# V projection reworked to run one token tile per unit over a pair of weight slots, with attention steps moved earlier in the unit loop on ScalarE and VectorE

A Trainium2 kernel in raw Bass, reviewed for correctness before it was run.

## The reference

~~~python
import jax, jax.numpy as jnp
from jax import lax
import numpy as np
D_MODEL = 1024
BATCH = 1
SEQ = 256
DEPTH = 1
CONV_WIDTH = 512
CONV_KERNEL = 3
N_HEADS = 8
HEAD_DIM = 64
ATTN_WIDTH = N_HEADS * HEAD_DIM
MOBA_BLOCK = 256
MOBA_TOPK = 3
QUERY_CHUNK = 32
N_GROUPS = 4
EXPERTS_PER_GROUP = 8
N_EXPERTS = N_GROUPS * EXPERTS_PER_GROUP
EXPERT_TOPK = 2
D_EXPERT = 256
LN_EPS = 1e-5
IN_COLS = 3 * CONV_WIDTH + 3 * ATTN_WIDTH + 2 * D_MODEL
SPLITS = [CONV_WIDTH, 2 * CONV_WIDTH, 3 * CONV_WIDTH,
          3 * CONV_WIDTH + ATTN_WIDTH, 3 * CONV_WIDTH + 2 * ATTN_WIDTH,
          3 * CONV_WIDTH + 3 * ATTN_WIDTH, 3 * CONV_WIDTH + 3 * ATTN_WIDTH + D_MODEL]
kernel_name = 'hybrid_conv_moba_hmoe'
def layer_norm(x, g, b):
    xf = x.astype(jnp.float32)
    mu = jnp.mean(xf, axis=-1, keepdims=True)
    var = jnp.mean(jnp.square(xf - mu), axis=-1, keepdims=True)
    return ((xf - mu) * lax.rsqrt(var + LN_EPS) * g + b).astype(x.dtype)
def causal_depthwise_conv(u, w):
    return lax.conv_general_dilated(
        u, w[:, None, :].astype(u.dtype), window_strides=(1,),
        padding=[(CONV_KERNEL - 1, 0)], dimension_numbers=('NWC', 'WIO', 'NWC'),
        feature_group_count=u.shape[-1])
def alibi_slopes():
    return jnp.asarray(2.0 ** (-8.0 * np.arange(1, N_HEADS + 1) / N_HEADS), jnp.float32)
def moba_attention(q, k, v, slopes):
    nb_, h_, s_, hd = q.shape
    s_pad = -(-s_ // MOBA_BLOCK) * MOBA_BLOCK
    pad = ((0, 0), (0, 0), (0, s_pad - s_), (0, 0))
    nblk = s_pad // MOBA_BLOCK
    kb = jnp.pad(k, pad).reshape(nb_, h_, nblk, MOBA_BLOCK, hd)
    vb = jnp.pad(v, pad).reshape(nb_, h_, nblk, MOBA_BLOCK, hd)
    kmean = jnp.mean(kb, axis=3)
    topk = min(MOBA_TOPK, nblk)
    n_chunks = s_ // QUERY_CHUNK
    qc = q.reshape(nb_, h_, n_chunks, QUERY_CHUNK, hd).transpose(2, 0, 1, 3, 4)
    scale = HEAD_DIM ** -0.5
    bidx = jnp.arange(nb_)[:, None, None, None]
    hidx = jnp.arange(h_)[None, :, None, None]
    offs = jnp.arange(MOBA_BLOCK)
    blk_ids = jnp.arange(nblk)
    def chunk_step(args):
        ci, qi = args
        t = ci * QUERY_CHUNK + jnp.arange(QUERY_CHUNK)
        own = (ci * QUERY_CHUNK) // MOBA_BLOCK
        gate = jnp.einsum('bhqd,bhnd->bhqn', qi, kmean).astype(jnp.float32)
        gate = jnp.where(blk_ids < own, gate, -jnp.inf)
        _, sel = lax.top_k(gate, topk)
        sel_valid = sel < own
        k_sel = kb[bidx, hidx, sel]
        v_sel = vb[bidx, hidx, sel]
        pos_past = sel[..., None] * MOBA_BLOCK + offs
        s_past = jnp.einsum('bhqd,bhqnkd->bhqnk', qi, k_sel).astype(jnp.float32) * scale
        s_past = s_past - slopes[:, None, None, None] * (t[:, None, None] - pos_past)
        s_past = jnp.where(sel_valid[..., None], s_past, -jnp.inf)
        k_own = lax.dynamic_slice_in_dim(kb, own, 1, axis=2)[:, :, 0]
        v_own = lax.dynamic_slice_in_dim(vb, own, 1, axis=2)[:, :, 0]
        pos_own = own * MOBA_BLOCK + offs
        s_own = jnp.einsum('bhqd,bhkd->bhqk', qi, k_own).astype(jnp.float32) * scale
        s_own = s_own - slopes[:, None, None] * (t[:, None] - pos_own)
        s_own = jnp.where(pos_own <= t[:, None], s_own, -jnp.inf)
        scores = jnp.concatenate(
            [s_past.reshape(nb_, h_, QUERY_CHUNK, topk * MOBA_BLOCK), s_own], axis=-1)
        p = jax.nn.softmax(scores, axis=-1).astype(v.dtype)
        p_past = p[..., :topk * MOBA_BLOCK].reshape(nb_, h_, QUERY_CHUNK, topk, MOBA_BLOCK)
        p_own = p[..., topk * MOBA_BLOCK:]
        return (jnp.einsum('bhqnk,bhqnkd->bhqd', p_past, v_sel)
                + jnp.einsum('bhqk,bhkd->bhqd', p_own, v_own))
    out = lax.map(chunk_step, (jnp.arange(n_chunks), qc))
    return out.transpose(1, 2, 0, 3, 4).reshape(nb_, h_, s_, hd)
def hybrid_mixer(x, w_in, conv_w, w_out_conv, w_out_attn, w_o, slopes):
    nb_, s_, _ = x.shape
    proj = jnp.einsum('bsd,dc->bsc', x, w_in)
    c_b, c_c, c_x, q, k, v, g_a, g_b = jnp.split(proj, SPLITS, axis=-1)
    y_conv = jnp.einsum('bsc,cd->bsd', c_b * causal_depthwise_conv(c_c * c_x, conv_w), w_out_conv)
    heads = lambda z: z.reshape(nb_, s_, N_HEADS, HEAD_DIM).transpose(0, 2, 1, 3)
    o = moba_attention(heads(q), heads(k), heads(v), slopes)
    o = o.transpose(0, 2, 1, 3).reshape(nb_, s_, ATTN_WIDTH)
    y_attn = jnp.einsum('bsc,cd->bsd', o, w_out_attn)
    y = jax.nn.sigmoid(g_a) * y_conv + jax.nn.sigmoid(g_b) * y_attn
    return jnp.einsum('bsd,de->bse', y, w_o)
def hierarchical_moe(x, w_router_group, w_router_expert, w_gate, w_up, w_down):
    nb_, s_, d_ = x.shape
    xt = x.reshape(-1, d_)
    g_prob = jax.nn.softmax((xt @ w_router_group).astype(jnp.float32), axis=-1)
    g_top_p, g_top = lax.top_k(g_prob, 1)
    e_logits = (xt @ w_router_expert).astype(jnp.float32).reshape(-1, N_GROUPS, EXPERTS_PER_GROUP)
    e_in_group = jnp.take_along_axis(e_logits, g_top[:, :, None], axis=1)[:, 0]
    e_top_logit, e_top = lax.top_k(e_in_group, EXPERT_TOPK)
    gate = g_top_p * jax.nn.softmax(e_top_logit, axis=-1)
    expert_id = g_top * EXPERTS_PER_GROUP + e_top
    combine = jnp.sum(jax.nn.one_hot(expert_id, N_EXPERTS, dtype=jnp.float32)
                      * gate[..., None], axis=1)
    h = (jax.nn.silu(jnp.einsum('td,edf->tef', xt, w_gate))
         * jnp.einsum('td,edf->tef', xt, w_up)
         * combine[..., None].astype(x.dtype))
    return jnp.einsum('tef,efd->td', h, w_down).reshape(nb_, s_, d_)
def setup_inputs(seed: int = 0) -> dict:
    key = jax.random.key(seed)
    ks = jax.random.split(key, 16)
    beta = (8.0 * DEPTH) ** -0.25
    nrm = lambda k, shape, sc: jax.random.normal(k, shape, jnp.float32) * sc
    ones = lambda n: jnp.ones((n,), jnp.float32)
    col_scale = jnp.concatenate([
        ones(CONV_WIDTH), ones(CONV_WIDTH), beta * ones(CONV_WIDTH),
        ones(ATTN_WIDTH), ones(ATTN_WIDTH), beta * ones(ATTN_WIDTH), ones(2 * D_MODEL)])
    return {
        'x': nrm(ks[0], (BATCH, SEQ, D_MODEL), 1.0),
        'w_in': nrm(ks[1], (DEPTH, D_MODEL, IN_COLS), D_MODEL ** -0.5) * col_scale,
        'conv_w': nrm(ks[2], (DEPTH, CONV_KERNEL, CONV_WIDTH), CONV_KERNEL ** -0.5),
        'w_out_conv': nrm(ks[3], (DEPTH, CONV_WIDTH, D_MODEL), beta * CONV_WIDTH ** -0.5),
        'w_out_attn': nrm(ks[4], (DEPTH, ATTN_WIDTH, D_MODEL), beta * ATTN_WIDTH ** -0.5),
        'w_o': nrm(ks[5], (DEPTH, D_MODEL, D_MODEL), beta * D_MODEL ** -0.5),
        'ln1_g': 1.0 + nrm(ks[6], (DEPTH, D_MODEL), 0.02),
        'ln1_b': nrm(ks[7], (DEPTH, D_MODEL), 0.02),
        'w_router_group': nrm(ks[8], (DEPTH, D_MODEL, N_GROUPS), D_MODEL ** -0.5),
        'w_router_expert': nrm(ks[9], (DEPTH, D_MODEL, N_EXPERTS), D_MODEL ** -0.5),
        'w_gate': nrm(ks[10], (DEPTH, N_EXPERTS, D_MODEL, D_EXPERT), beta * D_MODEL ** -0.5),
        'w_up': nrm(ks[11], (DEPTH, N_EXPERTS, D_MODEL, D_EXPERT), beta * D_MODEL ** -0.5),
        'w_down': nrm(ks[12], (DEPTH, N_EXPERTS, D_EXPERT, D_MODEL), beta * D_EXPERT ** -0.5),
        'ln2_g': 1.0 + nrm(ks[13], (DEPTH, D_MODEL), 0.02),
        'ln2_b': nrm(ks[14], (DEPTH, D_MODEL), 0.02),
    }
def reference(x, w_in, conv_w, w_out_conv, w_out_attn, w_o, ln1_g, ln1_b,
              w_router_group, w_router_expert, w_gate, w_up, w_down, ln2_g, ln2_b):
    alpha = (2.0 * DEPTH) ** 0.25
    slopes = alibi_slopes()
    for l in range(DEPTH):
        mix = hybrid_mixer(x, w_in[l], conv_w[l], w_out_conv[l], w_out_attn[l], w_o[l], slopes)
        x = layer_norm(alpha * x + mix, ln1_g[l], ln1_b[l])
        ffn = hierarchical_moe(x, w_router_group[l], w_router_expert[l], w_gate[l], w_up[l], w_down[l])
        x = layer_norm(alpha * x + ffn, ln2_g[l], ln2_b[l])
    return x
_drawn_inputs = setup_inputs
def setup_inputs(seed=0):
    import zlib
    import numpy as np
    out = dict(_drawn_inputs(seed))
    spreads = {}
    factors = {'ln1_b': 2.755, 'ln2_g': 7.51, 'ln2_b': 7.873, 'ln1_g': 2.675}
    for name, (base, spread) in spreads.items():
        noise = np.random.default_rng([zlib.crc32(name.encode()), seed]).standard_normal(out[name].shape)
        drawn = base * np.exp(spread * noise) if base else spread * noise
        out[name] = __import__('jax').numpy.asarray(drawn.astype(out[name].dtype))
    for name, factor in factors.items():
        out[name] = (out[name] * factor).astype(out[name].dtype)
    return out
~~~

## The kernel before

This version passed the check below.

Parts that the change does not touch are left out, as marked.

~~~python
import numpy as np
import concourse.bass as bass
from concourse import mybir
from contextlib import ExitStack
F32 = mybir.dt.float32
F32R = mybir.dt.float32r
BF16 = mybir.dt.bfloat16
I32 = mybir.dt.int32
ALU = mybir.AluOpType
ACT = mybir.ActivationFunctionType
AX = mybir.AxisListType
P = 128
SEQ, DM = 256, 1024
TT = SEQ // P
KC = DM // P
CW, AW = 512, 512
CC = CW // P
NH, HD = 8, 64
NG, EPG, DE = 4, 8, 256
NE = NG * EPG
FC = DE // P
QE = 4
NQ = NE // QE
SLOTS = P // QE
NL = NG + NE
EPS = 1e-5
ALPHA = 2.0 ** 0.25
SCALE = HD ** -0.5
MASKED = -1e30
MAX_ROUNDS = NQ + TT * SEQ // SLOTS
N_CONSTS = 10
N_SMALL = 16 * 7
FAR = 1e6
COL_B, COL_C, COL_X, COL_Q, COL_K, COL_V = (CW * i for i in range(6))
COL_GA = 3 * CW + 3 * AW
COL_GB = COL_GA + DM
GRP = 2 * P
NRAW, NSPL = 2, 4
HALF = 512
def hybrid_block(nc, x, w_in, conv_w, w_out_conv, w_out_attn, w_o, ln1_g, ln1_b,
# ... lines 41 to 56 left out
    with ctx:
        def sb(name, shape, dt=F32, where=ctx):
            return where.enter_context(nc.sbuf_tensor(name, shape, dt))
        def sem(name):
            return ctx.enter_context(nc.semaphore(name))
# ... lines 62 to 92 left out
        kT = sb("kT", [P, CC, SEQ], where=dn_scope)
        vv = sb("vv", [P, TT, AW], where=dn_scope)
        dist = sb("dist", [P, 3, P], where=dn_scope)
        sc = sb("sc", [P, 2, 3, P], where=dn_scope)
# ... lines 97 to 106 left out
        mix_scope = ExitStack()
        xh = sb("xh", [P, KC, SEQ], F32R, mix_scope)
        xl = sb("xl", [P, KC, SEQ], F32R, mix_scope)
        raw = sb("raw", [P, NRAW, KC * GRP], where=mix_scope)
        wh = sb("wh", [P, NSPL, KC * P], F32R, mix_scope)
        wl = sb("wl", [P, NSPL, KC * P], F32R, mix_scope)
        zh = sb("zh", [P, CC, SEQ], F32R, mix_scope)
        zl = sb("zl", [P, CC, SEQ], F32R, mix_scope)
# ... lines 115 to 133 left out
        bank = [ctx.enter_context(nc.psum_tensor(f"bank{i}", [P, HALF], F32)) for i in range(8)]
# ... lines 135 to 150 left out
        hi_done = sem("hi_done")
        lo_done = sem("lo_done")
        unit_done = sem("unit_done")
        evac_a = sem("evac_a")
        evac_v = sem("evac_v")
        score_ps = sem("score_ps")
# ... lines 157 to 210 left out
        NA = len(phase_a)
        PB = NA + len(lead)
        JP = KC // 2
        START = {"q": COL_Q, "k": COL_K, "v": COL_V, "cc": COL_C, "cx": COL_X, "cb": COL_B,
# ... lines 215 to 218 left out
        UNITS = 2 * len(sequence)
        U0 = 2 * PB
        UPJ = 8
        UA = 12
        assert U0 % NSPL == 0 and PB % NRAW == 0 and UPJ % NSPL == 0
        def unit(n):
            return sequence[n // 2][0], 2 * sequence[n // 2][1] + n % 2
# ... lines 226 to 231 left out
        def _(sp):
            def load_pair(slot, kind, idx):
                s = raw_in[slot]
                dst = raw[:, slot, :].rearrange("p (k c) -> p k c", k=KC)
                if kind in START:
                    for k in (0, KC // 2):
                        sp.dma_start(dst[:, k:k + KC // 2, :],
                                     win_v[:, k:k + KC // 2, bass.ds(idx * GRP + START[kind], GRP)]
                                     ).then_inc(s, 16)
                elif kind == "ca":
                    sp.dma_start(dst[:, 0:CC, :], wc_v[:, :, bass.ds(idx * GRP, GRP)]).then_inc(s, 16)
                    sp.dma_start(dst[:, CC:KC, :], wa_v[:, :, bass.ds(idx * GRP, GRP)]).then_inc(s, 16)
                else:
                    for i in range(2):
                        sp.dma_start(dst[:, :, i * P:(i + 1) * P],
                                     wo_v[:, bass.ds(idx * 2 + i, 1), :].rearrange(
                                         "p a (k c) -> p (a k) c", k=KC)).then_inc(s, 16)
            def load_gu(h, q, experts):
                for e in experts:
                    for c, src in ((0, wg_v), (DE, wu_v)):
                        sp.dma_start(gu[h][:, e, :, c:c + DE],
                                     src[:, bass.ds(q * QE + e, 1), :, :]).then_inc(gu_in[h], 16)
            def load_dn(q):
                for h in range(2):
# ... lines 256 to 262 left out
            for n in range(PB):
                if n >= NRAW:
                    sp.wait_ge(lo_done, 2 * (n - NRAW + 1))
                load_pair(n % NRAW, *sequence[n])
                if n == 1:
                    for dst, src in ((wr[:, :, 0:NG], wrg_v), (wr[:, :, NG:NL], wre_v),
                                     (gcol[:, :], gcol_v), (bcol[:, :], bcol_v),
                                     (convw[:, :, 0], convw_v[:, :, 0]), (convw[:, :, 1], convw_v[:, :, 1]),
                                     (convw[:, :, 2], convw_v[:, :, 2])):
                        sp.dma_start(dst, src, allow_slow_non_contiguous=True).then_inc(small_in, 16)
                for _ in range(0 if n < NRAW else 2 if n % 3 == 0 else 1):
                    if ahead:
                        e, c, k = ahead.pop(0)
                        ks = slice(k * KC // 2, (k + 1) * KC // 2)
                        sp.dma_start(gu0[:, e, ks, c * DE:(c + 1) * DE],
                                     (wg_v, wu_v)[c][:, e, ks, :]).then_inc(gu_in[0], 16)
            assert not ahead
            with sp.Fori(0, JP - 1) as j:
                for i, (kind, idx) in enumerate((("ca", j), ("ga", j + 1), ("gb", j + 1), ("wo", j))):
                    sp.wait_ge(lo_done, UPJ * j + 2 * (PB + i - NRAW + 1))
                    load_pair((PB + i) % NRAW, kind, idx)
            for n in range(len(sequence) - 2, len(sequence)):
                sp.wait_ge(lo_done, 2 * (n - NRAW + 1))
                load_pair(n % NRAW, *sequence[n])
            sp.wait_ge(pv_ps, CC)
# ... lines 288 to 304 left out
            for t in range(TT):
                for h in range(2):
                    cols = slice(h * HALF, (h + 1) * HALF)
                    sp.wait_ge(x1_done, TT + 2 * t + h + 1)
                    sp.dma_start(out_v[:, t, cols], x1[:, t, cols]).then_inc(out_done, 16)
# ... lines 310 to 348 left out
                else:
                    pool.wait_ge(x1_done, TT)
                pool.dma_start(lng[:, :], g[0:1, :].broadcast_to([P, DM])).then_inc(ln_in, 16)
                pool.dma_start(lnb[:, :], b[0:1, :].broadcast_to([P, DM])).then_inc(ln_in, 16)
                for t in range(TT):
                    pool.wait_ge(moment_done, TT * n + t + 1)
                    pool.tensor_tensor(rstd[:, t:t + 1], moments[:, t, 1:2], half_neg[:, 0:1],
                                       ALU.pow).then_inc(rstd_done, 1)
        @block.scalar
        def _(act):
            def high(n, j=None):
                pair, s, more = n // 2, n % NSPL, 0 if j is None else j
                if n % 2 == 0:
                    act.wait_ge(raw_in[pair % NRAW], more * 16 * UPJ // NRAW + 32 * (pair // NRAW + 1))
                if n >= NSPL:
                    act.wait_ge(unit_done, more * UPJ + n - NSPL + 1)
                act.activation(wh[:, s, :].rearrange("p (k c) -> p k c", k=KC),
                               raw[:, pair % NRAW, :].rearrange("p (k c) -> p k c", k=KC)
                               [:, :, n % 2 * P:(n % 2 + 1) * P], ACT.Copy).then_inc(hi_done, 1)
            def attention(i):
                c = i // 3
                if i % 3 == 0 and 1 <= c <= CC:
                    for j in range(2):
                        act.wait_ge(pT_ps, 2 * (c - 1) + j + 1)
                        if c >= 2:
                            act.wait_ge(pv_ps, c - 1)
                        act.activation(pT[:, j, :, :],
                                       bank[2 + j][:, 0:3 * P].rearrange("p (b q) -> p b q", b=3),
                                       ACT.Copy).then_inc(pT_done, 1)
                if i % 3 == 0 and c < CC:
                    for j in range(2):
                        act.wait_ge(nmax_done, 2 * c + j + 1)
                        act.activation(sc[:, j, 0, :], sc[:, j, 0, :], ACT.Exp, bias=nmax[:, j, 0:1],
                                       accum_out=rsum[:, j, 0:1])
                        act.activation(sc[:, j, 1:3, :], sc[:, j, 1:3, :], ACT.Exp,
                                       bias=nmax[:, j, 1:2], accum_out=rsum[:, j, 1:2]
                                       ).then_inc(exp_done, 1)
                if i % 3 == 2 and 1 <= c <= CC:
                    act.wait_ge(pv_ps, c)
                    act.activation(oh[:, c - 1, :], bank[6 + (c - 1) % 2][:, 0:SEQ],
                                   ACT.Copy).then_inc(oh_done, 1)
            for b in range(KC // 2):
                act.wait_ge(xT_ps, b + 1)
                act.activation(xh[:, 2 * b:2 * b + 2, :],
                               bank[b][:, :].rearrange("p (k s) -> p k s", k=2),
                               ACT.Copy).then_inc(xh_done, 1)
            for n in range(NSPL):
                high(n)
            for n in range(U0):
                kind, c = unit(n)
                src = bank[4 + n % 2][:, 0:SEQ]
                if kind in ("q", "k", "v", "cc"):
                    act.wait_ge(unit_done, n + 1)
                if kind == "q":
                    act.activation(qT[:, c, :], src, ACT.Copy, scale=SCALE).then_inc(evac_a, 1)
                elif kind == "k":
                    act.activation(kT[:, c, :], src, ACT.Copy).then_inc(evac_a, 1)
                elif kind == "v":
                    act.activation(vv[:, :, c * P:(c + 1) * P],
                                   src.rearrange("p (t c) -> p t c", t=TT), ACT.Copy).then_inc(evac_a, 1)
                elif kind == "cc":
                    if c >= 2:
                        act.wait_ge(evac_v, evacuated(n - 4)[1])
                    act.activation(cc_t[:, c % 2, :], src, ACT.Copy).then_inc(evac_a, 1)
                high(n + NSPL)
                if kind == "cb":
                    act.wait_ge(z_done, c + 1)
                    act.activation(zh[:, c, :], z_t[:, :], ACT.Copy).then_inc(zh_done, 1)
                if n >= UA:
                    attention(n - UA)
            def gates():
                for m in range(2):
                    act.activation(sig[:, m, :], bank[4 + m][:, :], ACT.Sigmoid).then_inc(sig_done, 1)
            def y_high(j, m):
                act.wait_ge(y_done, 2 * j + m + 1)
                act.activation(yh[:, m, :], yt[:, m, :], ACT.Copy).then_inc(yh_done, 1)
            act.wait_ge(unit_done, U0)
            gates()
            with act.Fori(0, JP - 1) as j:
                for i in range(UPJ):
                    high(U0 + i + NSPL, j)
                    if i in (1, 2):
                        y_high(j, i - 1)
                    if i == 5:
                        act.wait_ge(unit_done, UPJ * j + U0 + 6)
                        gates()
            for m in range(2):
                y_high(JP - 1, m)
            for t in range(TT):
                act.wait_ge(shift_done, t + 1)
                for h in range(2):
                    act.activation(x1[:, t, h * HALF:(h + 1) * HALF], bank[2 * t + h][:, :],
                                   ACT.Identity, scale=rstd[:, t:t + 1],
                                   bias=shift[:, t:t + 1]).then_inc(norm_done, 1)
            for t in range(TT):
                for g in range(2):
                    b = 4 + 2 * t + g
                    act.wait_ge(x1T_ps, b - 3)
                    act.activation(x1T[:, g * KC // 2:(g + 1) * KC // 2, t * P:(t + 1) * P],
                                   bank[b][:, :].rearrange("p (k s) -> p k s", s=P),
                                   ACT.Copy).then_inc(bank_free[b], 1)
            act.wait_ge(gexp_in, 1)
            act.activation(e_out, e_in, ACT.Exp).then_inc(gexp_done, 1)
            act.wait_ge(rounds_done, 1)
            with act.Fori(0, act.value_load(bounds[0:1, NQ:NQ + 1], min_val=NQ, max_val=MAX_ROUNDS)) as c:
                act.wait_ge(xg_ps, 2 * c + 1)
                act.activation(xg[:, 0:KC // 2, :], bank[4][:, :].rearrange("p (k s) -> p k s", s=P),
                               ACT.Copy).then_inc(xg_a, 1)
                act.wait_ge(put_ps, c + 1)
                act.activation(put[:, :], bank[7][:, SEQ:2 * SEQ], ACT.Copy).then_inc(put_done, 1)
                act.wait_ge(gu_ps, c + 1)
                act.activation(sg[:, :], bank[6][:, 0:DE], ACT.Sigmoid).then_inc(sg_done, 1)
                act.wait_ge(hT_ps, c + 1)
                act.activation(hT[:, :, :], bank[7][:, 0:SEQ].rearrange("p (j s) -> p j s", j=FC),
                               ACT.Copy).then_inc(bank_free[7], 1)
                act.wait_ge(y_ps, 2 * c + 1)
                act.activation(ys[:, 0:HALF], bank[4][:, :], ACT.Copy).then_inc(bank_free[4], 1)
        @block.vector
        def _(dve):
            linked = [0]
            def link(ins):
# ... lines 470 to 472 left out
            def low(n, j=None):
                pair, s, more = n // 2, n % NSPL, 0 if j is None else j
                dve.wait_ge(hi_done, more * UPJ + n + 1)
                dve.tensor_tensor(wl[:, s, :].rearrange("p (k c) -> p k c", k=KC),
                                  raw[:, pair % NRAW, :].rearrange("p (k c) -> p k c", k=KC)
                                  [:, :, n % 2 * P:(n % 2 + 1) * P],
                                  wh[:, s, :].bitcast(F32).rearrange("p (k c) -> p k c", k=KC),
                                  ALU.subtract).then_inc(lo_done, 1)
            def attention(i):
                c = i // 3
                if i % 3 == 0 and c < CC:
                    for j in range(2):
                        dve.wait_ge(score_ps, 2 * c + j + 1)
                        if c >= 1:
                            dve.wait_ge(pT_ps, 2 * c)
                        dve.scalar_tensor_tensor(
                            sc[:, j, :, :], dist[:, :, :], float(2.0 ** (-8.0 * (2 * c + j + 1) / NH)),
                            bank[j][:, 0:3 * P].rearrange("p (b k) -> p b k", b=3),
                            ALU.mult, ALU.add).then_inc(score_sb, 1)
                    for j in range(2):
                        dve.wait_ge(score_sb, 2 * c + j + 1)
                        dve.tensor_reduce(nmax[:, j, 0:1], sc[:, j, 0, :], AX.X, ALU.max, negate=True)
                        dve.tensor_reduce(nmax[:, j, 1:2], sc[:, j, 1:3, :], AX.XY, ALU.max,
                                          negate=True).then_inc(nmax_done, 1)
                if i % 3 == 1 and c < CC:
                    dve.wait_ge(exp_done, 2 * c + 2)
                    link(dve.reciprocal(rinv[:, :, :], rsum[:, :, :]))
                    for j in range(2):
                        dve.tensor_scalar(sc[:, j, 0, :], sc[:, j, 0, :], rinv[:, j, 0:1], None, ALU.mult)
                        dve.tensor_scalar(sc[:, j, 1:3, :], sc[:, j, 1:3, :], rinv[:, j, 1:2], None,
                                          ALU.mult).then_inc(prob_done, 1)
                if i % 3 == 2 and 1 <= c <= CC:
                    dve.wait_ge(oh_done, c)
                    dve.tensor_tensor(ol[:, c - 1, :], bank[6 + (c - 1) % 2][:, 0:SEQ],
                                      oh[:, c - 1, :].bitcast(F32), ALU.subtract).then_inc(ol_done, 1)
            link(dve.memset(u_t[:, :, 0:2], 0.0))
            for b in range(KC // 2):
                dve.wait_ge(xh_done, b + 1)
                dve.tensor_tensor(xl[:, 2 * b:2 * b + 2, :],
                                  bank[b][:, :].rearrange("p (k s) -> p k s", k=2),
                                  xh[:, 2 * b:2 * b + 2, :].bitcast(F32),
                                  ALU.subtract).then_inc(xl_done, 1)
            for n in range(NSPL):
                low(n)
            dve.wait_ge(consts, N_CONSTS)
            dve.wait_ge(small_in, N_SMALL)
            gb, bb = (v[:, :].unsqueeze(2).to_broadcast([P, KC, NL]) for v in (gcol, bcol))
            link(dve.tensor_tensor(wrb[:, :, :], wr[:, :, :], bb, ALU.mult))
            dve.tensor_tensor(wr[:, :, :], wr[:, :, :], gb, ALU.mult).then_inc(wrb_done, 1)
            for n in range(U0):
                kind, c = unit(n)
                src = bank[4 + n % 2][:, 0:SEQ]
                u, cv = u_t[:, c % 2, :], cv_t[:, c % 2, :]
                if kind == "cx":
                    dve.wait_ge(unit_done, n + 1)
                    dve.wait_ge(evac_a, evacuated(n - 2)[1])
                    dve.tensor_tensor(u[:, 2:], src, cc_t[:, c % 2, :], ALU.mult).then_inc(evac_v, 1)
                if kind == "cb":
                    dve.wait_ge(unit_done, n + 1)
                    dve.tensor_tensor(z_t[:, :], src, cv, ALU.mult).then_inc(evac_v, 1)
                    dve.wait_ge(evac_v, evacuated(n)[1])
                    dve.engine_nop().then_inc(z_done, 1)
                low(n + NSPL)
                if kind == "cx":
                    dve.wait_ge(evac_v, evacuated(n)[1])
                    link(dve.tensor_scalar(cv, u[:, 2:], convw[:, c, 2:3], None, ALU.mult))
                    link(dve.scalar_tensor_tensor(cv, u[:, 1:1 + SEQ], convw[:, c, 1:2], cv,
                                                  ALU.mult, ALU.add))
                    link(dve.scalar_tensor_tensor(cv, u[:, 0:SEQ], convw[:, c, 0:1], cv,
                                                  ALU.mult, ALU.add))
                if kind == "cb":
                    dve.wait_ge(zh_done, c + 1)
                    dve.tensor_tensor(zl[:, c, :], z_t[:, :], zh[:, c, :].bitcast(F32),
                                      ALU.subtract).then_inc(zl_done, 1)
                    dve.wait_ge(zl_done, c + 1)
                if n == 2:
                    dve.wait_ge(bias_ps, 1)
                    dve.tensor_copy(rbias[:, :], bank[6][:, 0:NL]).then_inc(bias_read, 1)
                if n >= UA:
                    attention(n - UA)
            def y_chunk(j, m):
                dve.wait_ge(unit_done, UPJ * j + U0 + m + 1)
                dve.wait_ge(sig_done, 2 * j + m + 1)
                dve.tensor_tensor(sig[:, m, :], sig[:, m, :], bank[6 + m][:, :],
                                  ALU.mult).then_inc(y_link, 1)
                dve.wait_ge(y_link, 2 * j + m + 1)
                dve.tensor_tensor(yt[:, m, :], sig[:, m, 0:SEQ], sig[:, m, SEQ:2 * SEQ],
                                  ALU.add).then_inc(y_done, 1)
            def y_low(j, m):
                dve.wait_ge(yh_done, 2 * j + m + 1)
                dve.tensor_tensor(yl[:, m, :], yt[:, m, :], yh[:, m, :].bitcast(F32),
                                  ALU.subtract).then_inc(yl_done, 1)
            with dve.Fori(0, JP - 1) as j:
                for i in range(UPJ):
                    if i < 2:
                        y_chunk(j, i)
                    low(U0 + i + NSPL, j)
                    if i in (2, 3):
                        y_low(j, i - 2)
            for m in range(2):
                y_chunk(JP - 1, m)
            for m in range(2):
                y_low(JP - 1, m)
            def variance(t):
                link(dve.bn_aggr(moments[:, t, :], stats[:, t, :, :]))
                dve.tensor_scalar(moments[:, t, 1:2], moments[:, t, 1:2], EPS, None,
                                  ALU.add).then_inc(moment_done, 1)
            for t in range(TT):
                dve.wait_ge(acc_done, t + 1)
                dve.bn_stats(stats[:, t, 0, :], bank[2 * t][:, :])
                link(dve.bn_stats(stats[:, t, 1, :], bank[2 * t + 1][:, :]))
                variance(t)
            for t in range(TT):
                dve.wait_ge(rstd_done, t + 1)
                dve.scalar_tensor_tensor(shift[:, t:t + 1], moments[:, t, 0:1], -1.0, rstd[:, t:t + 1],
                                         ALU.mult, ALU.mult).then_inc(shift_done, 1)
            dve.wait_ge(ln_in, 32)
            for t in range(TT):
                dve.wait_ge(x1T_ps, 2 * t + 2)
                link(dve.tensor_tensor(x1[:, t, :], x1[:, t, :], lng[:, :], ALU.mult))
                dve.tensor_tensor(x1[:, t, :], x1[:, t, :], lnb[:, :], ALU.add).then_inc(x1_done, 1)
            def over(v, n):
                return v.unsqueeze(2).to_broadcast([P, TT, n])
            def first_max(v, key, n, top, eq, hot, scratch):
                link(dve.tensor_reduce(top, v, AX.X, ALU.max))
                for t in range(TT):
                    ins = dve.scalar_tensor_tensor(eq[:, t, :], v[:, t, :], top[:, t:t + 1], key,
                                                   ALU.is_ge, ALU.mult)
                link(ins)
                link(dve.tensor_reduce(scratch, eq, AX.X, ALU.max))
                link(dve.tensor_tensor(hot, eq, over(scratch, n), ALU.is_equal))
# ... lines 604 to 684 left out
            for t in range(TT):
                for h in range(2):
                    cols = slice(h * HALF, (h + 1) * HALF)
                    ins = dve.scalar_tensor_tensor(x1[:, t, cols], bank[2 * t + h][:, :], moments[:, t, 0:1],
                                                   lng[:, cols], ALU.subtract, ALU.mult)
                link(ins)
                dve.wait_ge(rstd_done, TT + t + 1)
                for h in range(2):
                    cols = slice(h * HALF, (h + 1) * HALF)
                    dve.scalar_tensor_tensor(x1[:, t, cols], x1[:, t, cols], rstd[:, t:t + 1],
                                             lnb[:, cols], ALU.mult, ALU.add).then_inc(x1_done, 1)
        @block.tensor
        def _(pe):
            def low_words(n):
                s = n % NSPL
                return (wh[:, s, :].rearrange("p (k c) -> p k c", k=KC),
                        wl[:, s, :].rearrange("p (k c) -> p k c", k=KC))
            def product(dst, n, ks, high_in, low_in):
                h, l = low_words(n)
                for i, k in enumerate(ks):
                    for w, v in ((h, high_in), (h, low_in), (l, high_in)):
                        mm = pe.matmul(dst, w[:, k, :], v[:, i, :], start=(i == 0 and w is h and v is high_in),
                                       stop=(i == len(ks) - 1 and w is l))
                return mm
            def seed(signal):
                for t in range(TT):
                    for h in range(2):
                        mm = pe.matmul(bank[2 * t + h][:, :], alpha_i[:, :], x1[:, t, h * HALF:(h + 1) * HALF],
                                       start=True, stop=True, skip_group_check=True)
                        if signal:
                            mm.then_inc(added, 1)
            def attention(i):
                c = i // 3
                if i % 3 == 0 and 1 <= c <= CC:
                    d = c - 1
                    if d >= 1:
                        pe.wait_ge(pT_done, 2 * d)
                    for j in range(2):
# ... lines 723 to 725 left out
                        mm.then_inc(pT_ps, 1)
                if i % 3 == 0 and c < CC:
                    if c >= 1:
                        pe.wait_ge(score_sb, 2 * c)
                    for j in range(2):
                        hp = slice(HD * j, HD * (j + 1))
                        pe.matmul(bank[j][:, 0:P], qT[hp, c, 0:P], kT[hp, c, 0:P], start=True, stop=True)
                    for j in range(2):
                        hp = slice(HD * j, HD * (j + 1))
                        pe.matmul(bank[j][:, P:3 * P], qT[hp, c, P:SEQ], kT[hp, c, :],
                                  start=True, stop=True).then_inc(score_ps, 1)
                if i % 3 == 2 and 1 <= c <= CC:
                    d = c - 1
                    pe.wait_ge(pT_done, 2 * d + 2)
                    if d >= 2:
                        pe.wait_ge(ol_done, d - 1)
                    if d == 0:
                        pe.wait_ge(bias_read, 1)
                    for b, keys in ((0, slice(0, 2)), (1, slice(2, 3))):
                        for j in range(2):
                            dst = bank[6 + d % 2][HD * j:HD * (j + 1), b * P:SEQ]
                            cols = slice((2 * d + j) * HD, (2 * d + j + 1) * HD)
                            mm = pe.matmul(dst, vv[:, b, cols],
                                           pT[:, j, keys, :].rearrange("p b q -> p (b q)"),
                                           start=(b == 0), stop=(b == 1), skip_group_check=True)
                    mm.then_inc(pv_ps, 1)
            pe.wait_ge(ident_done, 1)
            pe.wait_ge(x_in, 16 * TT)
            for b in range(KC // 2):
                for k in (2 * b, 2 * b + 1):
                    for t in range(TT):
                        mm = pe.transpose(bank[b][:, (k % 2) * SEQ + t * P:(k % 2) * SEQ + (t + 1) * P],
                                          x1[:, t, k::KC], ident[:, :])
                mm.then_inc(xT_ps, 1)
            pe.wait_ge(xl_done, KC // 2)
            for n in range(U0):
                kind, c = unit(n)
                if n >= UA:
                    if n == UA:
                        pe.wait_ge(evac_a, UA)
                    attention(n - UA)
                if n == 2:
                    pe.wait_ge(wrb_done, 1)
                    for k in range(KC):
                        mm = pe.matmul(bank[6][:, 0:NL], ones[:, :], wrb[:, k, :],
                                       start=(k == 0), stop=(k == KC - 1))
                    mm.then_inc(bias_ps, 1)
                if n == U0 - 1:
                    pe.wait_ge(consts, N_CONSTS)
                    pe.wait_ge(score_sb, NH)
                    pe.wait_ge(pT_done, NH)
                    seed(False)
                pe.wait_ge(lo_done, n + 1)
                if n < 2 * NA:
                    if n >= 2:
                        on_act, count = evacuated(n - 2)
                        pe.wait_ge(evac_a if on_act else evac_v, count)
                    dst = bank[4 + n % 2][:, 0:SEQ]
                else:
                    on_act, count = evacuated(2 * NA - 1 - (n == 2 * NA))
                    if c < 2 and kind == "ga":
                        pe.wait_ge(evac_a if on_act else evac_v, count)
                    half = 0 if kind == "ga" else 1
                    dst = bank[4 + n % 2][:, half * SEQ:(half + 1) * SEQ]
                if kind == "v":
                    h, l = low_words(n)
                    for t in range(TT):
                        for k in range(KC):
                            for v, w in ((xh, h), (xh, l), (xl, h)):
                                mm = pe.matmul(dst[:, t * P:(t + 1) * P], v[:, k, t * P:(t + 1) * P],
                                               w[:, k, :], start=(k == 0 and v is xh and w is h),
                                               stop=(k == KC - 1 and v is xl))
                else:
                    mm = product(dst, n, range(KC), xh, xl)
                mm.then_inc(unit_done, 1)
            def branches(j, m):
                pe.wait_ge(lo_done, UPJ * j + U0 + m + 1)
                product(bank[6 + m][:, 0:SEQ], U0 + m, range(CC), zh, zl)
                product(bank[6 + m][:, SEQ:2 * SEQ], U0 + m, range(CC, KC), oh, ol).then_inc(unit_done, 1)
            def merge(j, m, at, in_loop=True):
                n = U0 + at + m
                pe.wait_ge(lo_done, UPJ * j + n + 1)
                pe.wait_ge(yl_done, 2 * j + m + 1)
                s = n % NSPL
                for t in range(TT):
                    for v, w in ((yh, wh), (yh, wl), (yl, wh)):
                        for h in range(2):
                            mm = pe.matmul(bank[2 * t + h][:, :], v[:, m, t * P:(t + 1) * P],
                                           w[:, s, h * HALF:(h + 1) * HALF],
                                           start=False, stop=True, skip_group_check=True)
                    if m == 1 and not in_loop:
                        mm.then_inc(acc_done, 1)
                if in_loop or m == 0:
                    mm.then_inc(unit_done, 1)
            pe.wait_ge(ol_done, CC)
            pe.wait_ge(zl_done, CC)
            with pe.Fori(0, JP - 1) as j:
                for m in range(2):
                    branches(j, m)
                pe.wait_ge(sig_done, 2 * j + 2)
                for i in range(2, 6):
                    pe.wait_ge(lo_done, UPJ * j + U0 + i + 1)
                    half = i // 2 - 1
                    product(bank[4 + i % 2][:, half * SEQ:(half + 1) * SEQ], U0 + i, range(KC),
                            xh, xl).then_inc(unit_done, 1)
                for m in range(2):
                    merge(j, m, 6)
            for m in range(2):
                branches(JP - 1, m)
            for m in range(2):
                merge(JP - 1, m, 2, False)
            pe.wait_ge(y_done, KC)
            for t in range(TT):
                pe.wait_ge(norm_done, 2 * (t + 1))
                for k in range(KC):
                    mm = pe.transpose(bank[4 + 2 * t + k // 4][:, (k % 4) * P:(k % 4 + 1) * P],
                                      x1[:, t, k::KC], ident[:, :])
                    if k % 4 == 3:
                        mm.then_inc(x1T_ps, 1)
            for t in range(TT):
                pe.wait_ge(bank_free[4 + 2 * t], 1)
                pe.wait_ge(bank_free[5 + 2 * t], 1)
                for k in range(KC):
# ... lines 849 to 862 left out
            with pe.Fori(0, NQ // 2) as o:
                for half in range(2):
# ... lines 865 to 868 left out
                    with pe.Fori(first, end) as c:
# ... lines 870 to 889 left out
                        for k in range(KC):
                            for e in range(QE):
                                g = slice(SLOTS * e, SLOTS * (e + 1))
                                mm = pe.matmul(bank[6][g, :], xg[:, k, g], w[:, e, k, :],
                                               start=(k == 0), stop=(k == KC - 1))
# ... lines 895 to 902 left out
                        for h in range(2):
                            pe.wait_ge(dn_in[h], QE * 16 * (q + 1))
                            for j in range(FC):
                                for e in range(QE):
                                    g = slice(SLOTS * e, SLOTS * (e + 1))
                                    mm = pe.matmul(bank[4 + h][g, :], hT[:, j, g],
                                                   dn[:, e, j, h * HALF:(h + 1) * HALF],
# ... lines 910 to 917 left out
_INS = ['x', 'w_in', 'conv_w', 'w_out_conv', 'w_out_attn', 'w_o', 'ln1_g', 'ln1_b',
        'w_router_group', 'w_router_expert', 'w_gate', 'w_up', 'w_down', 'ln2_g', 'ln2_b']
def kernel(**inputs):
# ... lines 921 to 926 left out
    for name in _INS:
        a = _np.ascontiguousarray(inputs[name])
        arrays[f"in_{name}"] = a
        args.append(nc.dram_tensor(f"in_{name}", a.shape, _mybir.dt.from_np(a.dtype),
                                   kind="ExternalInput").ap())
    args.append(nc.dram_tensor("out_0", (1, SEQ, DM), _mybir.dt.float32, kind="ExternalOutput").ap())
# ... lines 933 to 936 left out
~~~

## The change

The V projection used 128-column products, two token tiles per unit. It now gives each unit of a pair one token tile and streams both weight slots of the pair as one 256-column moving operand, which halves the matmul count and lets the evacuation write one contiguous run of `vv`. The ScalarE and VectorE loops call `attention(n - UA)` at the top of each trip, matching TensorE's order, so attention work no longer queues behind the current unit's evacuation and weight splitting.

~~~diff
--- before.py
+++ after.py
@@ -396,27 +396,27 @@
                 high(n)
             for n in range(U0):
                 kind, c = unit(n)
                 src = bank[4 + n % 2][:, 0:SEQ]
+                if n >= UA:
+                    attention(n - UA)
                 if kind in ("q", "k", "v", "cc"):
                     act.wait_ge(unit_done, n + 1)
                 if kind == "q":
                     act.activation(qT[:, c, :], src, ACT.Copy, scale=SCALE).then_inc(evac_a, 1)
                 elif kind == "k":
                     act.activation(kT[:, c, :], src, ACT.Copy).then_inc(evac_a, 1)
                 elif kind == "v":
-                    act.activation(vv[:, :, c * P:(c + 1) * P],
-                                   src.rearrange("p (t c) -> p t c", t=TT), ACT.Copy).then_inc(evac_a, 1)
+                    act.activation(vv[:, n % 2, c // 2 * GRP:(c // 2 + 1) * GRP], src,
+                                   ACT.Copy).then_inc(evac_a, 1)
                 elif kind == "cc":
                     if c >= 2:
                         act.wait_ge(evac_v, evacuated(n - 4)[1])
                     act.activation(cc_t[:, c % 2, :], src, ACT.Copy).then_inc(evac_a, 1)
                 high(n + NSPL)
                 if kind == "cb":
                     act.wait_ge(z_done, c + 1)
                     act.activation(zh[:, c, :], z_t[:, :], ACT.Copy).then_inc(zh_done, 1)
-                if n >= UA:
-                    attention(n - UA)
             def gates():
                 for m in range(2):
                     act.activation(sig[:, m, :], bank[4 + m][:, :], ACT.Sigmoid).then_inc(sig_done, 1)
             def y_high(j, m):
@@ -522,8 +522,10 @@
             for n in range(U0):
                 kind, c = unit(n)
                 src = bank[4 + n % 2][:, 0:SEQ]
                 u, cv = u_t[:, c % 2, :], cv_t[:, c % 2, :]
+                if n >= UA:
+                    attention(n - UA)
                 if kind == "cx":
                     dve.wait_ge(unit_done, n + 1)
                     dve.wait_ge(evac_a, evacuated(n - 2)[1])
                     dve.tensor_tensor(u[:, 2:], src, cc_t[:, c % 2, :], ALU.mult).then_inc(evac_v, 1)
@@ -547,10 +549,8 @@
                     dve.wait_ge(zl_done, c + 1)
                 if n == 2:
                     dve.wait_ge(bias_ps, 1)
                     dve.tensor_copy(rbias[:, :], bank[6][:, 0:NL]).then_inc(bias_read, 1)
-                if n >= UA:
-                    attention(n - UA)
             def y_chunk(j, m):
                 dve.wait_ge(unit_done, UPJ * j + U0 + m + 1)
                 dve.wait_ge(sig_done, 2 * j + m + 1)
                 dve.tensor_tensor(sig[:, m, :], sig[:, m, :], bank[6 + m][:, :],
@@ -787,15 +787,17 @@
                         pe.wait_ge(evac_a if on_act else evac_v, count)
                     half = 0 if kind == "ga" else 1
                     dst = bank[4 + n % 2][:, half * SEQ:(half + 1) * SEQ]
                 if kind == "v":
-                    h, l = low_words(n)
-                    for t in range(TT):
-                        for k in range(KC):
-                            for v, w in ((xh, h), (xh, l), (xl, h)):
-                                mm = pe.matmul(dst[:, t * P:(t + 1) * P], v[:, k, t * P:(t + 1) * P],
-                                               w[:, k, :], start=(k == 0 and v is xh and w is h),
-                                               stop=(k == KC - 1 and v is xl))
+                    t, s = n % 2, n // 2 * 2 % NSPL
+                    if t == 0:
+                        pe.wait_ge(lo_done, n + 2)
+                    for k in range(KC):
+                        ws = slice(k * P, (k + 1) * P)
+                        for v, w in ((xh, wh), (xh, wl), (xl, wh)):
+                            mm = pe.matmul(dst, v[:, k, t * P:(t + 1) * P], w[:, s:s + 2, ws],
+                                           start=(k == 0 and v is xh and w is wh),
+                                           stop=(k == KC - 1 and v is xl))
                 else:
                     mm = product(dst, n, range(KC), xh, xl)
                 mm.then_inc(unit_done, 1)
             def branches(j, m):
~~~

## The check

The check is the build for the chip, then a run in the instruction-level simulator with its race detector on. The run must end, and the outputs must be finite and agree with the reference within bounds. The ways it can end:

A. it passes
B. a data race: two accesses to the same memory (SBUF, PSUM or DRAM) that nothing orders, a PSUM bank conflict among them
C. a semaphore race: a wait that different increments can meet, or an increment or clear that is not ordered with a wait and can change what the wait sees
D. deadlock or hang: instructions wait on each other for ever, whether the build finds the cycle, the simulator stops, or the run times out
E. NaN or inf turns up in an output or on the way
F. wrong values: finite, but they differ from the reference by more than the check allows
G. a read of memory that was never written or still holds another tile's data, or an access out of bounds
H. the build refuses the kernel: no space, an operand or instruction that the hardware rules do not allow, or a check of the builder such as low-precision accumulation
I. the chip stops the program with an error

## The review, before the run

**Weight slots `wh`/`wl` (highest risk).** There are four slots (`NSPL = 4`). ScalarE writes `wh` in `high`, VectorE writes `wl` in `low`, and TensorE reads both.

Before the change, unit n read only slot n % 4. The release rule matches that: `act.wait_ge(unit_done, more * UPJ + n - NSPL + 1)` lets `high(n)` overwrite the slot once unit n-4 is done.

The new V code uses `t, s = n % 2, n // 2 * 2 % NSPL` and reads `w[:, s:s + 2, ws]`. Both units of a pair now read both slots. For an even unit a:
- Fill side: unit a needs slot (a+1)%4 early, and `pe.wait_ge(lo_done, n + 2)` covers that.
- Release of the odd slot: `high(a+5)` waits `unit_done >= a+2`, after both readers. Safe.
- Release of the even slot: `high(a+4)` waits `unit_done >= a+1`, so only unit a has finished. Unit a+1 still reads slot a%4 in all 24 matmuls.

`UA = 12` and `pe.wait_ge(evac_a, UA)` indicate that q, k and v fill units 0–11. If V is units 8–11, take a = 8. ScalarE on trip 8 waits `unit_done >= 9`, evacuates bank 4, then `high(12)` writes `wh[:, 0, :]`. Meanwhile TensorE runs unit 9 with s = 0 and reads `wh[:, 0:2, ...]`.

Other edges that might order the two:
- `raw_in` for pair 6 follows an SP load gated by `lo_done >= 10`, which unit 8 also needs. It carries nothing from unit 9.
- Unit 9 waits `lo_done >= 10` and the evacuation of unit 7, both earlier than `high(12)`. Neither makes ScalarE wait.
- `low(12)` waits only `hi_done >= 13`, so the write of `wl[:, 0, :]` has the same gap.

The Trainium skill's architecture overview says engines run in parallel and meet only through semaphores. So the write and the read are unordered. The argument holds for any even a, so the omitted phase order does not matter. DMA latency may often delay `high(12)` past unit 9, but that is timing, not order.

**V values and layout.** `dst` is 128 tokens of tile t by 256 columns. Slot s holds the first 128 columns and s+1 the next. `vv[:, n % 2, c // 2 * GRP:(c // 2 + 1) * GRP]` matches, since c // 2 is the pair index. The start flag is set only on the first product. The output is 1 KiB, inside one bank. Correct if the weights stay intact.

**Operand shape.** The moving operand is `[128, 2, 128]` against a 2-D `[128, 256]` output. The counts agree and the partition stays in dim 0. A builder shape check could object, a small risk.

**PSUM banks 4/5.** Up to unit 25, unit n still waits for the evacuation of n-2. Evacuation now follows attention on ScalarE and VectorE, but the counts are unchanged. Safe.

**Deadlock from the moved attention.** TensorE runs attention(i) before unit i+12 and needs units up to i+11, whose splits were issued by trip i+7.
- Trip 12: `evac_a >= 12` is met by ScalarE trip 11, before its attention(0).
- Trip 16: VectorE needs `exp_done >= 4` from ScalarE trip 15, then `unit_done >= 17`. ScalarE's `high(20)` precedes its `z_done` wait.
- Trip 18: `pT_ps`, `pv_ps >= 1` and `nmax_done` all come from work before unit 18.
- Trip 27: `score_sb >= 8` comes from trip 21 and `pT_done >= 8` from trip 24.

No cycle found.

**Attention buffers.** `sc`, `nmax`, `rsum`, `pT`, `oh`, `ol` and banks 0–3, 6, 7 keep their waits and counts. `vv`, `qT` and `kT` are covered by `evac_a >= 12`. `z_t` is still guarded by `zh_done`.

**Semaphore counts.** One `unit_done`, `evac_a`, `hi_done` and `lo_done` per V unit, as before. The extra `lo_done` wait is a plain threshold.

**Least trusted place.** The reuse of the even slot of a V pair: `high(a+4)` and `low(a+4)` against unit a+1's matmuls.

Chances: A 4%, B 84%, C 1%, D 2%, E 1%, F 3%, G 1%, H 4%, I 0%.

Forecast: B

## The result

The version failed with a data race.

~~~text
RaceCondition: Single-core race (core 0)
WRITE(wh) without proper synchronization with prior op READ(wh) which is PE instruction #243, but this WRITE is only synchronized with PE instructions through #240.
Prior Instruction I-1593 :  PE Matmult out=[dt.float32@bank5_set:[[512, 128], [1, 256]]] in=[dt.float32r@wh_set:[[4096, 128], [1024, 2], [1, 128]], dt.float32r@xl_set+128:[[2048, 128], [1, 128]]] start_tensor_calc=False stop_tensor_calc=False tile_size=(128, 128) tile_position=(0, 0) 
Current Instruction I-534 : ACT Activation wait:S[unit_done]>=9 out=[dt.float32r@wh_set:[[4096, 128], [1, 1024]]] in=[dt.float32@raw_set:[[4096, 128], [256, 8], [1, 128]], 0, 1, 0] func=ActivationFunctionType.Copy  update:S[hi_done]++1
~~~

## The repair

A later version passed the same check. Against the failing version:

~~~diff
--- before.py
+++ after.py
@@ -355,19 +355,20 @@
                     pool.tensor_tensor(rstd[:, t:t + 1], moments[:, t, 1:2], half_neg[:, 0:1],
                                        ALU.pow).then_inc(rstd_done, 1)
         @block.scalar
         def _(act):
             def high(n, j=None):
                 pair, s, more = n // 2, n % NSPL, 0 if j is None else j
                 if n % 2 == 0:
                     act.wait_ge(raw_in[pair % NRAW], more * 16 * UPJ // NRAW + 32 * (pair // NRAW + 1))
                 if n >= NSPL:
-                    act.wait_ge(unit_done, more * UPJ + n - NSPL + 1)
+                    by_pair = n % 2 == 0 and unit(n - NSPL)[0] == "v"
+                    act.wait_ge(unit_done, more * UPJ + n - NSPL + 1 + by_pair)
                 act.activation(wh[:, s, :].rearrange("p (k c) -> p k c", k=KC),
                                raw[:, pair % NRAW, :].rearrange("p (k c) -> p k c", k=KC)
                                [:, :, n % 2 * P:(n % 2 + 1) * P], ACT.Copy).then_inc(hi_done, 1)
             def attention(i):
                 c = i // 3
                 if i % 3 == 0 and 1 <= c <= CC:
                     for j in range(2):
                         act.wait_ge(pT_ps, 2 * (c - 1) + j + 1)
                         if c >= 2:
~~~

## Why

**The fault.** The change widened what a V unit reads and left the rule that frees the slots alone. The new code picks `t, s = n % 2, n // 2 * 2 % NSPL` and reads `w[:, s:s + 2, ws]`. Both units of a V pair therefore read both slots of the pair. ScalarE's `high` still frees a slot after one unit: `act.wait_ge(unit_done, more * UPJ + n - NSPL + 1)`.

**The arithmetic.** The stopped write carries `wait:S[unit_done]>=9`. With `more = 0`, n - 4 + 1 = 9 gives n = 12, so this is `high(12)`, issued in ScalarE's trip 8. It writes slot 12 % 4 = 0, which matches `wh_set:[[4096, 128], [1, 1024]]` with no offset.

The read goes to `bank5`, so its unit is odd and t = 1. Its weights are `[1024, 2]` from offset 0, meaning s = 0 and k = 0. Its other operand is `xl_set+128`, which is the third product, `(xl, wh)`, for token tile 1.

Counting TensorE's matmuls and transposes places both numbers in the message:
- 2 × 8 = 16 transposes for `xT_ps`;
- 8 bias matmuls at n = 2;
- 24 matmuls in each of units 0 to 8, so 216.

The sum is 240. PE #240 is the last matmul of unit 8, and #243 is the third of unit 9.

The order of events is then:
1. Unit 8 ends and `unit_done` becomes 9.
2. TensorE goes on to unit 9, which reads slots 0 and 1.
3. ScalarE passes its wait for 9, evacuates bank 4 and writes slot 0 in `high(12)`.

Nothing orders step 3 after the reads of step 2. That is the message's "only synchronized with PE instructions through #240".

Before the change, unit 9 read slot 1 only, so waiting for unit 8 was enough to refill slot 0.

**The repair.** `by_pair` is 1 when n is even and `unit(n - NSPL)[0] == "v"`, and it is added to the threshold. `high(12)` now waits for 10, the end of unit 9. `high(14)` waits for 12, the end of unit 11. This adds the missing order, so it cures the fault and does not merely quiet the detector.

The odd slots needed nothing. `high(13)` already waits for 13 - 4 + 1 = 10, after both readers.

`wl` needed no line of its own. `low(12)` waits `hi_done` >= 13, so it follows `high(12)` and inherits the stronger wait.

The new wait cannot close a cycle with unit 9. That unit needs `low(9)`, issued in VectorE's trip 5, and the evacuation of unit 7. Both come before `high(12)` is reached.

**What has no part in it.** The repair leaves the moved `attention` calls, the new `vv` evacuation, the extra `pe.wait_ge(lo_done, n + 2)` and the `[128, 2, 128]` moving operand as they were, and that version passed. The reported write belongs to trip 8, before `attention` starts at `UA = 12`.

**What is not settled.** The run stopped at the first race, so the same gap on `wl` and at `high(14)` follows from the code but was not run. The message does not say how many later reads of unit 9 would have met new words, nor why it names #243 when #241 reads the same words of slot 0.

## On a chip

Yes, it could do harm: ScalarE could put unit 12's high words into slot 0 while TensorE still multiplies unit 9 with that slot, giving wrong V values for the second token tile. This rests on the code and on the Trainium skill's architecture overview, which says that the engines run in parallel, meet only through semaphores, and that unsynchronised access to shared memory is a real hazard. It was not run on a chip.

## The review in hindsight

The review was right in letter and place. The deciding step was to list the readers of each slot separately for the even and the odd half, and to compare them with the release threshold: "`high(a+4)` waits `unit_done >= a+1`, so only unit a has finished." It then put in a = 8 and reached `unit_done >= 9`, slot 0 and unit 9: the first stands in the tool's message, and the other two follow from its operands. It also looked for indirect order through `raw_in`, `lo_done` and the evacuations before calling the pair unordered.

One remark is weak, though it decides nothing: "DMA latency may often delay `high(12)` past unit 9". The load for pair 6 waits for `lo_done` >= 10. `low(9)` supplies that in VectorE's trip 5, after a `high(9)` that needs only `unit_done` >= 6. The load can therefore start while units 6 to 8 are still to run, so the delay was assumed and not worked out.

## What to carry to other kernels

When a consumer is changed to read several slots of a ring at once, recount the last reader of every slot and compare it with the wait that lets the producer refill that slot. A wait added on the fill side, such as the one for `lo_done`, does nothing for the release side. Here the odd slot stayed safe and only the even slot lost its order, so check each slot of the group separately.
